# A change to a kernel

A Trainium2 kernel in raw Bass. Each change is traced through the code before it is run; then its result is given, and at the end why.

## The inputs

From the reference program:

~~~python
D_MODEL = 2048
BATCH = 1
SEQ = 256
DEPTH = 1
CHUNK = 64
N_META = 16
LEFT_PAD = CHUNK - N_META
Q_BLOCK = 128
MLA_HEADS = 16
Q_LORA = 512
KV_LORA = 512
QK_NOPE = 128
QK_ROPE = 64
V_HEAD = 128
MLA_WIDTH = MLA_HEADS * V_HEAD
MLA_SCALE = (QK_NOPE + QK_ROPE) ** -0.5
RET_HEADS = 8
RET_DK = 256
RET_DV = 256
RET_WIDTH = RET_HEADS * RET_DV
ROPE_BASE = 10000.0
IN_SIZES = (Q_LORA, KV_LORA, QK_ROPE, RET_HEADS * RET_DK, RET_HEADS * RET_DK, RET_WIDTH, RET_WIDTH, D_MODEL, D_MODEL)
IN_WIDTH = sum(IN_SIZES)
N_GROUPS = 4
EXPERTS_PER_GROUP = 8
N_EXPERTS = N_GROUPS * EXPERTS_PER_GROUP
TOP_K = 2
D_FF_EXPERT = 512
MOE_BLOCK = 128
ALPHA = (2.0 * DEPTH) ** 0.25
BETA = (8.0 * DEPTH) ** -0.25
LN_EPS = 1e-5
kernel_name = 'hybrid_mla_retention_hmoe_deepnorm'
_drawn_inputs = setup_inputs
def setup_inputs(seed: int = 0) -> dict:
    key = jax.random.key(seed)
    ks = jax.random.split(key, 24)
    f32 = jnp.float32
    def nrm(k, shape, scale):
        return jax.random.normal(k, shape, f32) * scale
    return {
        'x': nrm(ks[0], (BATCH, SEQ, D_MODEL), 1.0),
        'meta': nrm(ks[1], (N_META, D_MODEL), 1.0),
        'ln_in_g': 1.0 + nrm(ks[2], (D_MODEL,), 0.02),
        'ln_in_b': nrm(ks[3], (D_MODEL,), 0.02),
        'w_in': nrm(ks[4], (DEPTH, D_MODEL, IN_WIDTH), D_MODEL ** -0.5),
        'w_uq': nrm(ks[5], (DEPTH, Q_LORA, MLA_HEADS * (QK_NOPE + QK_ROPE)), Q_LORA ** -0.5),
        'w_ukv': nrm(ks[6], (DEPTH, KV_LORA, MLA_HEADS * (QK_NOPE + V_HEAD)), KV_LORA ** -0.5),
        'cq_g': 1.0 + nrm(ks[7], (DEPTH, Q_LORA), 0.02),
        'ckv_g': 1.0 + nrm(ks[8], (DEPTH, KV_LORA), 0.02),
        'ret_gn_g': 1.0 + nrm(ks[9], (DEPTH, RET_WIDTH), 0.02),
        'w_pa': nrm(ks[10], (DEPTH, MLA_WIDTH, D_MODEL), BETA * MLA_WIDTH ** -0.5),
        'w_pb': nrm(ks[11], (DEPTH, RET_WIDTH, D_MODEL), BETA * RET_WIDTH ** -0.5),
        'w_out': nrm(ks[12], (DEPTH, D_MODEL, D_MODEL), BETA * D_MODEL ** -0.5),
        'ln1_g': 1.0 + nrm(ks[13], (DEPTH, D_MODEL), 0.02),
        'ln1_b': nrm(ks[14], (DEPTH, D_MODEL), 0.02),
        'w_group': nrm(ks[15], (DEPTH, D_MODEL, N_GROUPS), D_MODEL ** -0.5),
        'b_group': nrm(ks[16], (DEPTH, N_GROUPS), 0.01),
        'w_expert': nrm(ks[17], (DEPTH, D_MODEL, N_EXPERTS), D_MODEL ** -0.5),
        'b_expert': nrm(ks[18], (DEPTH, N_EXPERTS), 0.01),
        'w1': nrm(ks[19], (DEPTH, N_EXPERTS, D_MODEL, D_FF_EXPERT), D_MODEL ** -0.5),
        'w3': nrm(ks[20], (DEPTH, N_EXPERTS, D_MODEL, D_FF_EXPERT), D_MODEL ** -0.5),
        'w2': nrm(ks[21], (DEPTH, N_EXPERTS, D_FF_EXPERT, D_MODEL), BETA * D_FF_EXPERT ** -0.5),
        'ln2_g': 1.0 + nrm(ks[22], (DEPTH, D_MODEL), 0.02),
        'ln2_b': nrm(ks[23], (DEPTH, D_MODEL), 0.02),
    }
def setup_inputs(seed=0):
    import zlib
    import numpy as np
    out = dict(_drawn_inputs(seed))
    spreads = {}
    factors = {'w_uq': 2.671,
     'cq_g': 8.0,
     'ckv_g': 8.0,
     'ret_gn_g': 32.166,
     'b_expert': 16.603,
     'ln2_g': 22.495,
     'ln2_b': 22.981,
     'b_group': 40.806}
    for name, (base, spread) in spreads.items():
        noise = np.random.default_rng([zlib.crc32(name.encode()), seed]).standard_normal(out[name].shape)
        drawn = base * np.exp(spread * noise) if base else spread * noise
        out[name] = __import__('jax').numpy.asarray(drawn.astype(out[name].dtype))
    for name, factor in factors.items():
        out[name] = (out[name] * factor).astype(out[name].dtype)
    return out
~~~

## The kernel

This version passes the check below. Parts that the changes do not touch are left out, as marked.

~~~python
from contextlib import ExitStack
import concourse.bass as bass
from concourse import mybir
F32 = mybir.dt.float32
F32R = mybir.dt.float32r
I32 = mybir.dt.int32
U32 = mybir.dt.uint32
ALU = mybir.AluOpType
ACT = mybir.ActivationFunctionType
AXX = mybir.AxisListType.X
P = 128
D_MODEL = 2048
KD = D_MODEL // P
N_META = 16
SEQ = 256
TT = SEQ // P
# ... lines 17 to 58 left out
        self.eng, self.sem, self.count, self.shift = eng, sem, 0, 0
# ... lines 60 to 68 left out
def moe_trunk(nc, ins, out):
# ... lines 70 to 78 left out
    def sem(name):
        return ctx.enter_context(nc.semaphore(name))
    with ctx:
# ... lines 82 to 84 left out
        hth = place("hth", [P, KD, LT], 98304, F32R)
        htl = place("htl", [P, KD, LT], 115712, F32R)
        oth = place("oth", [P, KD, SEQ], 133120, F32R)
        otl = place("otl", [P, KD, SEQ], 149504, F32R)
        xin = place("xin", [P, TT, D_MODEL], 133120)
        xme = place("xme", [N_META, D_MODEL], 149504)
        mrg = place("mrg", [P, TT, D_MODEL], 165888)
# ... lines 92 to 140 left out
        lngb = place("lngb", [P, 2, KD], K0 + 6336)
        lng, lnb = lngb[:, 0, :], lngb[:, 1, :]
        cg = place("cg", [P, 2, KR], K0 + 6464)
        gng = place("gng", [P, KD], K0 + 6496)
# ... lines 145 to 153 left out
        grow = place("grow", [2 * KD, P], K0 + 7072)
# ... lines 155 to 248 left out
        xh1 = place("xh1", [P, TT, KD, P], 98304, F32R)
        xl1 = place("xl1", [P, TT, KD, P], 114688, F32R)
        xg = place("xg", [P, 2, KD, 2, 2 * SLOTS], 131072, F32R)
        yt = place("yt", [P, KD, SEQ], 115712)
        acc = place("acc", [P, TT, D_MODEL], 32768)
        hx = place("hx", [P, KF, 2 * SLOTS], 163840, F32R)
        hx2 = place("hx2", [P, KF, 2 * SLOTS], 131072, F32R)
        yall = place("yall", [P, 2, D_MODEL], 165888)
        ln1g = place("ln1g", [P, D_MODEL], 191488)
        ln1b = place("ln1b", [P, D_MODEL], 183296)
        wr = place("wr", [P, KD, N_GROUPS + N_EXP], 199680)
        g1t = place("g1t", [P, KD], 201984)
        b1t = place("b1t", [P, KD], 202048)
        gwr = place("gwr", [P, KD, N_GROUPS + N_EXP], 202112)
        wsum = place("wsum", [P, 2, N_GROUPS + N_EXP], 204416)
        wsumb = place("wsumb", [P, 2, N_GROUPS + N_EXP], K0 + 3968)
        lraw = place("lraw", [P, TT, N_GROUPS + N_EXP], K0 + 4256)
        negmu = place("negmu", [P, TT], K0 + 4576)
        yrow = place("yrow", [P, TT, 2, D_MODEL], 0)
        ln2g = place("ln2g", [P, D_MODEL], 196608)
        ln2b = place("ln2b", [P, D_MODEL], 65536)
        M0 = 183296
        ab = place("ab", [P, 2, FF], M0)
        sg = place("sg", [P, 4 * SLOTS], M0 + 4096)
        hv = place("hv", [P, KF, SLOTS], M0 + 5120)
        pg = place("pg", [P, TT, 2 * SLOTS], M0 + 11712, F32R)
        pd = place("pd", [P, TT, 2, 2 * SLOTS], M0 + 7168)
        wdc = place("wdc", [P, TT, 2, 2], M0 + 9216)
        wd = place("wd", [P, TT, N_EXP, 2], M0 + 9248)
        rk_ = place("rk_", [P, TT, N_EXP + 2], M0 + 9760)
        wt = place("wt", [P, TT, N_EXP], M0 + 10048)
        asg = place("asg", [P, TT, N_EXP], M0 + 10304)
        lg = place("lg", [P, TT, N_GROUPS + N_EXP], M0 + 10560)
        r1 = place("r1", [P, TT, N_EXP], M0 + 10848)
        r2 = place("r2", [P, TT, N_EXP], M0 + 11104)
        oh1 = place("oh1", [P, TT, N_EXP], M0 + 11360)
        rs = place("rs", [P, 24], M0 + 11616)
        oh2 = place("oh2", [P, TT, N_EXP], K0 + 4736)
        ohg = place("ohg", [P, TT, N_GROUPS], K0 + 4992)
        eg = place("eg", [P, TT, N_GROUPS], K0 + 5056)
        ex = place("ex", [P, TT, 2], K0 + 5120)
        gmask = place("gmask", [P, TT, N_GROUPS], K0 + 4608)
        slots2 = place("slots2", [P, 2 * SLOTS], K0 + 2560)
        before = place("before", [P, P], K0 + 3072)
        fold = place("fold", [P, SLOTS], K0 + 3584)
        order = place("order", [P, N_EXP], K0 + 3840)
        brt = place("brt", [P, N_GROUPS + N_EXP], K0 + 7616)
        nxf = place("nxf", [1, 4], K0 + 5664)
        nxi = place("nxi", [1, 4], K0 + 5696, I32)
        tokm = place("tokm", [P, TT], K0 + 5152)
        beyond = place("beyond", [P, 1], K0 + 5184)
        dest = place("dest", [P, 2], K0 + 5216, U32)
        wsc = place("wsc", [P, 2], K0 + 5248)
        gscr = nc.dram_tensor("gscr", (2, D_MODEL), F32).ap()
        yscr = nc.dram_tensor("yscr", (SCRATCH_ROWS, D_MODEL), F32).ap()
        s_c2 = sem("s_c2")
        s_tok = sem("s_tok")
        s_h1 = sem("s_h1")
        s_ws = sem("s_ws")
        s_wsp = sem("s_wsp")
        s_wsc = sem("s_wsc")
        s_co = sem("s_co")
# ... lines 311 to 317 stand in the diff
        s_asg = sem("s_asg")
        s_rank = sem("s_rank")
        s_mxr = sem("s_mxr")
        s_mxt = sem("s_mxt")
        s_nx = sem("s_nx")
        s_raw2 = [sem(f"s_raw2_{i}") for i in range(RING2)]
        s_wh2 = sem("s_wh2")
        s_wl2 = sem("s_wl2")
        s_used2 = sem("s_used2")
        s_ac = sem("s_ac")
        s_bc = sem("s_bc")
        s_pd = sem("s_pd")
        s_hm = sem("s_hm")
        s_sg = sem("s_sg")
        s_ha = sem("s_ha")
        s_hb = sem("s_hb")
        s_hp = sem("s_hp")
        s_hxh = sem("s_hxh")
        s_hxl = sem("s_hxl")
        s_pg = sem("s_pg")
        s_gt = sem("s_gt")
        s_xg = sem("s_xg")
        s_yc = sem("s_yc")
        s_yh = sem("s_yh")
        s_ye = [sem(f"s_ye{i}") for i in range(2)]
        s_scat = [sem(f"s_scat{i}") for i in range(2)]
        s_all = sem("s_all")
        s_y = [sem(f"s_y{i}") for i in range(2 * TT)]
        s_ln2 = sem("s_ln2")
        s_fin = sem("s_fin")
        s_next = sem("s_next")
        s_l2 = sem("s_l2")
        s_acc = sem("s_acc")
        s_ln2b = sem("s_ln2b")
        s_sum = sem("s_sum")
        s_mean = sem("s_mean")
        s_sq2 = sem("s_sq2")
        s_res = sem("s_res")
        w1, w3, w2 = ins["w1"][0], ins["w3"][0], ins["w2"][0]
        def split_units(turn, x):
            return (24 - len(XR)) * (turn + x // 24) + X_SPLIT[x % 24]
        def slot2(x):
            return (x + 4) % RING2
        def landed2(turn, x):
            return 16 * (24 // RING2 * turn + (x + 4) // RING2 + (slot2(x) >= 4))
        def done(eng, turn, x):
            eng.wait_ge(s_used2, 24 * turn + x + 1)
        def body(first):
            return [*range(4), *range(4, 20)] if first else [*range(-4, 20)]
        def step(x, first):
            return x if first and x < 4 else x + 4
        G_AT = (4, 6, 8, 10, 16, 18, 20, 22)
        FIRST_BANK = (7, 6, 5, 4, 3, 2, 1, 7)
        G_FIRST = (8, 9, 10, 11, 16, 18, 20, 22)
        LAST_BANK = (0, 1, 6, 7)
        def sync_experts(sp):
            def load(turn, x, src):
# ... lines 375 to 380 left out
                else:
                    if n == RING2:
                        sp.wait_ge(s_h1, TT)
                        sp.wait_ge(s_lg, 1)
# ... lines 385 to 398 left out
                    down(turn, 0, 2 * p - 1)
                up(turn, 4, w3, 2 * p)
                up(turn, 8, w1, 2 * p + 1)
                if last:
                    up(turn, 12, w3, 2 * p + 1)
                    down(turn, 16, 2 * p)
                else:
                    down(turn, 12, 2 * p)
                    up(turn, 16, w3, 2 * p + 1)
            def one_round(turn):
                pair(turn, 0, first=True)
                with sp.Fori(1, PAIRS - 1) as p:
                    pair(turn + p, p)
                pair(turn + PAIRS - 1, PAIRS - 1, last=True)
                down(turn + PAIRS - 1, 20, N_EXP - 1)
            one_round(0)
            sp.wait_ge(s_nx, 1)
            more = sp.value_load(nxi[0:1, 0:1], min_val=0, max_val=ROUNDS - 1)
            with sp.If(more > 0):
                with sp.Fori(0, more) as r:
                    one_round(PAIRS * (r + 1))
            sp.wait_ge(s_all, 1)
            for t in range(TT):
                for r in range(2):
                    sp.dma_start(yrow[:, t, r, :], yscr[SEQ * r + P * t:SEQ * r + P * (t + 1), :]).then_inc(s_y[2 * t + r], 16)
            sp.dma_start(ln2b[:, :], ins["ln2_b"].broadcast_to([P, D_MODEL])).then_inc(s_ln2b, 16)
            rows_out = out[0].rearrange("(t p) d -> p t d", p=P)
            for i in range(2 * TT):
                sp.wait_ge(s_fin, i + 1)
                t, c = i // 2, slice(D_MODEL // 2 * (i % 2), D_MODEL // 2 * (i % 2 + 1))
                sp.dma_start(rows_out[:, t, c], acc[:, t, c]).then_inc(s_res, 16)
            sp.wait_ge(s_res, 16 * 2 * TT)
        def stage_constants(pool):
            pool.wait_ge(s_m, 9)
            for dst, src in ((ln1g[:, :], ins["ln1_g"].broadcast_to([P, D_MODEL])),
                             (ln1b[:, :], ins["ln1_b"].broadcast_to([P, D_MODEL])),
                             (wr[:, :, 0:N_GROUPS], ins["w_group"][0].rearrange("(k p) n -> p k n", p=P)),
                             (wr[:, :, N_GROUPS:], ins["w_expert"][0].rearrange("(k p) n -> p k n", p=P)),
                             (brt[:, 0:N_GROUPS], ins["b_group"].broadcast_to([P, N_GROUPS])),
                             (brt[:, N_GROUPS:], ins["b_expert"].broadcast_to([P, N_EXP])),
                             (slots2[:, :], ins["slots"]), (before[:, :], ins["before"]),
                             (fold[:, :], ins["fold"]), (order[:, :], ins["order"])):
                pool.dma_start(dst, src).then_inc(s_c2, 16)
            for dst, src in ((g1t, ins["ln1_g"]), (b1t, ins["ln1_b"])):
                pool.dma_start(dst[:, :], src.rearrange("a (k p) -> p (a k)", p=P),
                               allow_slow_non_contiguous=True).then_inc(s_c2, 16)
            nc.gpsimd.iota(tokm[:, :], [[P, TT]], -OUTSIDE, 1,
                           allow_small_or_imprecise_dtypes=True).then_inc(s_tok, 1)
        def pool_experts(pool):
            def scatter(filled, par):
                pool.wait_ge(s_h1, TT)
                pool.wait_ge(s_ye[par], filled)
                pool.indirect_dma_start(yscr[:, :], bass.IndirectOffsetOnAxis(dest[0:SLOTS, par:par + 1], 0),
                                        yall[0:SLOTS, par, :], None, bounds_check=SCRATCH_ROWS - 1,
                                        oob_is_err=False).then_inc(s_scat[par], 16)
            def pairs(first, end):
# ... lines 455 to 460 stand in the diff
            with pool.If(more > 0):
                pairs(PAIRS + 1, PAIRS * (more + 1) + 1)
            for par in range(2):
                pool.wait_ge(s_scat[par], 16 * PAIRS * (more + 1))
            nc.gpsimd.tensor_tensor(marks[:, 5:6], half[:, 0:1], half[:, 0:1], ALU.mult).then_inc(s_all, 1)
        def scalar_experts(act):
            def hi(turn, x):
                if x % 24 in XR:
                    return
                act.wait_ge(s_raw2[slot2(x)], landed2(turn, x))
                if isinstance(turn, int) and 24 * turn + x < HELD:
                    act.wait_ge(s_wused, N_UNITS)
                else:
                    done(act, turn, x - HELD)
                nc.scalar.activation(wh2[:, x % HELD, :], raw2[:, slot2(x), :], ACT.Copy).then_inc(s_wh2, 1)
            def gathered(g, par, q, bank=None):
                act.wait_ge(s_gt, 8 * g + q + 1)
                nc.scalar.activation(xg[:, par, 2 * q:2 * q + 2, :, :],
                                     ps[:, bank or 7 - q % 2, :].rearrange("p (k a c) -> p k a c", k=2, a=2),
                                     ACT.Copy).then_inc(s_xg, 1)
            def copy_up(turn, x, j, v):
                done(act, turn, x)
                need(act, s_hm, j)
                nc.scalar.activation(ab[:, v, :], ps[:, v, :], ACT.Copy).then_inc((s_ac, s_bc)[v], 1)
            def sigmoid(j):
                act.wait_ge(s_hm, j + 1)
                nc.scalar.activation(sg[:, :], ps[:, 6, 0:4 * SLOTS], ACT.Sigmoid).then_inc(s_sg, 1)
            def outputs(turn, x, j, par, before_):
                done(act, turn, x)
                need(act, s_scat[par], 16 * before_)
                nc.scalar.activation(yall[0:SLOTS, par, :].rearrange("p (b c) -> p b c", b=4), ps[0:SLOTS, 2:6, :],
                                     ACT.Copy, scale=wsc[0:SLOTS, par:par + 1]).then_inc(s_yc, 1)
            def last_outputs(turn):
                for c in range(2):
                    b = LAST_BANK[2 * c]
                    if c == 0:
                        done(act, turn, 23)
                        need(act, s_scat[1], 16 * turn)
                    h = slice(D_MODEL // 2 * c, D_MODEL // 2 * (c + 1))
                    nc.scalar.activation(yall[0:SLOTS, 1, h].rearrange("p (b c) -> p b c", b=2), ps[0:SLOTS, b:b + 2, :],
                                         ACT.Copy, scale=wsc[0:SLOTS, 1:2]).then_inc((s_yh, s_yc)[c], 1)
            def pair(turn, par, first=False, early=None, last=False):
                for x in body(first):
                    k = step(x, first)
                    if k == 11:
                        copy_up(turn, x, 2 * turn, 1)
                    if k == (19 if last else 23):
                        copy_up(turn, x, 2 * turn + 1, 1)
                    hi(turn, x + HELD)
                    if k == 9 and early:
                        early()
                    if k == 0 and not first:
                        sigmoid(2 * turn - 1)
                    if k == 3:
                        copy_up(turn, x, 2 * turn, 0)
                    if k == 7 and not first:
# ... lines 517 to 528 left out
            def one_round(turn, early=None):
                if not early:
                    for q in range(8):
                        gathered(turn, 0, q)
                    for x in range(HELD):
                        hi(turn, x)
                pair(turn, 0, first=True, early=early)
                pair(turn + 1, 1)
                with act.Fori(1, PAIRS // 2 - 1) as i:
                    pair(turn + 2 * i, 0)
                    pair(turn + 2 * i + 1, 1)
                pair(turn + PAIRS - 2, 0)
                pair(turn + PAIRS - 1, 1, last=True)
                last_outputs(turn + PAIRS - 1)
            def weights_exp():
                for n in range(2):
                    act.wait_ge(s_r1, n + 1)
                    dst = eg if n == 0 else ex
                    nc.scalar.activation(dst[:, :, :], dst[:, :, :], ACT.Exp).then_inc(s_r2, 1)
            hi(0, 0)
            hi(0, 1)
            for t in range(TT):
                act.wait_ge(s_h1, t + 1)
                nc.scalar.activation(xh1[:, t, :, :], mrg[:, t, :].rearrange("q (p k) -> q k p", k=KD),
                                     ACT.Copy).then_inc(s_xh1, 1)
            hi(0, 2)
            hi(0, 3)
            for q in range(8):
                gathered(0, 0, q, FIRST_BANK[q])
            one_round(0, early=weights_exp)
            act.wait_ge(s_nx, 1)
            more = act.value_load(nxi[0:1, 0:1], min_val=0, max_val=ROUNDS - 1)
            with act.If(more > 0):
                with act.Fori(0, more) as r:
                    one_round(PAIRS * (r + 1))
            act.wait_ge(s_acc, 1)
            nc.scalar.activation(yrow[:, 0, 0, :], acc[:, 0, :], ACT.Identity, accum_out=mv[:, 0, 0:1]).then_inc(s_sum, 1)
            act.wait_ge(s_mean, 1)
            nc.scalar.activation(yrow[:, 0, 1, :], acc[:, 0, :], ACT.Square, bias=negmu[:, 0:1],
                                 accum_out=mv[:, 0, 1:2]).then_inc(s_sq2, 1)
        def vector_experts(dve, own):
            for t in range(TT):
                s = nc.vector.bn_aggr(mv[:, t, :], bst[:, t, :, :].rearrange("p a b -> p (a b)"))
            own.after(s)
            nc.vector.tensor_scalar_add(var[:, 0:2], mv[:, 0:2, 1], EPS).then_inc(s_var, 1)
            own.after(nc.vector.tensor_scalar_mul(negmu[:, :], mv[:, 0:2, 0], -1.0))
            dve.wait_ge(s_c2, 16 * 12)
            dve.wait_ge(s_yt, 4)
            for t in range(TT):
                s = nc.vector.scalar_tensor_tensor(mrg[:, t, :], mrg[:, t, :], negmu[:, t:t + 1], ln1g[:, :],
                                                   ALU.add, ALU.mult)
            own.after(s)
            dve.wait_ge(s_rstd, 2 * RET_PAIRS + 4)
            def stream(t):
                nc.vector.scalar_tensor_tensor(mrg[:, t, :], mrg[:, t, :], rstd[:, t:t + 1], ln1b[:, :], ALU.mult,
                                               ALU.add).then_inc(s_h1, 1)
# ... lines 585 to 591 stand in the diff
                dve.wait_ge(s_wh2, split_units(turn, x) + 1)
                nc.vector.tensor_tensor(wl2[:, slot2(x), :], raw2[:, slot2(x), :], wh2[:, x % HELD, :].bitcast(F32),
                                        ALU.subtract).then_inc(s_wl2, 1)
            for t in range(TT):
                stream(t)
            def b3(v, n):
                return v.unsqueeze(2).broadcast_to([P, TT, n])
            def first_max(values, n, oh, tmp, top):
                own.after(nc.vector.tensor_reduce(top, values, AXX, ALU.max))
                own.after(nc.vector.tensor_tensor(tmp, values, b3(top, n), ALU.is_ge))
                own.after(nc.vector.scalar_tensor_tensor(tmp, tmp, -64.0, order[:, 0:n].unsqueeze(1).broadcast_to([P, TT, n]),
                                                         ALU.mult, ALU.add))
                own.after(nc.vector.tensor_reduce(top, tmp, AXX, ALU.min))
                own.after(nc.vector.tensor_tensor(oh, tmp, b3(top, n), ALU.is_equal))
            G, E = N_GROUPS, N_EXP
            dve.wait_ge(s_lg, 1)
            for t in range(TT):
                s = nc.vector.scalar_tensor_tensor(lraw[:, t, :], wsumb[:, 0, :], negmu[:, t:t + 1],
                                                   ps[:, t, 0:G + E], ALU.mult, ALU.add)
            own.after(s)
            for t in range(TT):
                s = nc.vector.scalar_tensor_tensor(lg[:, t, :], lraw[:, t, :], rstd[:, t:t + 1], wsumb[:, 1, :],
                                                   ALU.mult, ALU.add)
            own.after(s)
            gl, el = lg[:, :, 0:G], lg[:, :, G:G + E]
            own.after(nc.vector.tensor_tensor(r1[:, :, 0:G], gl, brt[:, 0:G].unsqueeze(1).broadcast_to([P, TT, G]), ALU.add))
            first_max(r1[:, :, 0:G], G, ohg[:, :, :], r2[:, :, 0:G], rs[:, 0:2])
            own.after(nc.vector.tensor_scalar(gmask[:, :, :], ohg[:, :, :], -1.0, 1e30, ALU.add, ALU.mult))
            own.after(nc.vector.tensor_tensor(r1[:, :, :], el, brt[:, G:G + E].unsqueeze(1).broadcast_to([P, TT, E]), ALU.add))
            r14 = r1[:, :, :].rearrange("p t (g e) -> p t g e", g=G)
            own.after(nc.vector.tensor_tensor(r14, r14, gmask[:, :, :].unsqueeze(3).broadcast_to([P, TT, G, PER_GROUP]), ALU.add))
            first_max(r1[:, :, :], E, oh1[:, :, :], r2[:, :, :], rs[:, 8:10])
            own.after(nc.vector.scalar_tensor_tensor(r1[:, :, :], oh1[:, :, :], -4e30, r1[:, :, :], ALU.mult, ALU.add))
            first_max(r1[:, :, :], E, oh2[:, :, :], r2[:, :, :], rs[:, 8:10])
            nc.vector.tensor_tensor(asg[:, :, :], oh1[:, :, :], oh2[:, :, :], ALU.add).then_inc(s_asg, 1)
            dve.wait_ge(s_asg, 1)
            own.after(nc.vector.tensor_scalar(r1[:, :, :], asg[:, :, :], -1000.0, 1000.0, ALU.mult, ALU.add))
            dve.wait_ge(s_rank, 1)
            pr = ps[:, 6:8, 0:E]
            own.after(nc.vector.tensor_tensor(rk_[:, :, 0:E], pr, r1[:, :, :], ALU.add))
            own.after(nc.vector.tensor_scalar_add(rk_[:, :, E:E + 2], rk_[:, :, 0:2], -float(SLOTS)))
            def gather_matrix(g, col):
                need(dve, s_gt, 8 * g)
                slots = slots2[:, :].rearrange("p (a s) -> p a s", a=2).unsqueeze(1).broadcast_to([P, TT, 2, SLOTS])
                ranks = rk_[:, :, bass.ds(col, 2)].unsqueeze(3).broadcast_to([P, TT, 2, SLOTS])
                nc.vector.tensor_tensor(pg[:, :, :].rearrange("p t (a s) -> p t a s", a=2), slots, ranks,
                                        ALU.is_equal).then_inc(s_pg, 1)
# ... lines 639 to 646 stand in the diff
                own.after(nc.vector.tensor_reduce(rs[:, 2:4], gl, AXX, ALU.max))
                nc.vector.tensor_tensor(eg[:, :, :], gl, b3(rs[:, 2:4], G), ALU.subtract).then_inc(s_r1, 1)
                dve.wait_ge(s_mxr, 1)
                for k, oh in enumerate((oh1, oh2)):
                    own.after(nc.vector.tensor_tensor(r2[:, :, :], oh[:, :, :], el, ALU.mult))
                    own.after(nc.vector.tensor_reduce(rs[:, 10 + 2 * k:12 + 2 * k], r2[:, :, :], AXX, ALU.add))
                own.after(nc.vector.tensor_tensor(rs[:, 14:16], rs[:, 10:12], rs[:, 12:14], ALU.max))
                nc.vector.tensor_tensor(ex[:, :, 0], rs[:, 10:12], rs[:, 14:16], ALU.subtract)
                nc.vector.tensor_tensor(ex[:, :, 1], rs[:, 12:14], rs[:, 14:16], ALU.subtract).then_inc(s_r1, 1)
            def combine_weights():
                dve.wait_ge(s_mxt, 1)
                own.after(nc.vector.tensor_reduce(nxf[:, 0:1], ps[0:1, 5, 0:P], AXX, ALU.max))
                own.after(nc.vector.tensor_scalar(nxf[:, 1:2], nxf[:, 0:1], float(SLOTS), None, ALU.is_gt))
                own.after(nc.vector.scalar_tensor_tensor(nxf[:, 2:3], nxf[:, 0:1], float(2 * SLOTS), nxf[:, 1:2], ALU.is_gt, ALU.add))
                own.after(nc.vector.scalar_tensor_tensor(nxf[:, 3:4], nxf[:, 0:1], float(3 * SLOTS), nxf[:, 2:3], ALU.is_gt, ALU.add))
                nc.vector.tensor_copy(nxi[:, 0:1], nxf[:, 3:4]).then_inc(s_nx, 1)
                dve.wait_ge(s_r2, 2)
                own.after(nc.vector.tensor_reduce(rs[:, 4:6], eg[:, :, :], AXX, ALU.add))
                own.after(nc.vector.tensor_tensor(r2[:, :, 0:G], eg[:, :, :], ohg[:, :, :], ALU.mult))
                own.after(nc.vector.tensor_reduce(rs[:, 6:8], r2[:, :, 0:G], AXX, ALU.add))
                own.after(nc.vector.reciprocal(rs[:, 4:6], rs[:, 4:6]))
                own.after(nc.vector.tensor_tensor(rs[:, 6:8], rs[:, 6:8], rs[:, 4:6], ALU.mult))
                own.after(nc.vector.tensor_tensor(rs[:, 16:18], ex[:, :, 0], ex[:, :, 1], ALU.add))
                own.after(nc.vector.reciprocal(rs[:, 16:18], rs[:, 16:18]))
                own.after(nc.vector.tensor_tensor(rs[:, 16:18], rs[:, 16:18], rs[:, 6:8], ALU.mult))
                own.after(nc.vector.tensor_tensor(ex[:, :, :], ex[:, :, :], b3(rs[:, 16:18], 2), ALU.mult))
                own.after(nc.vector.tensor_tensor(wt[:, :, :], oh1[:, :, :], ex[:, :, 0:1].broadcast_to([P, TT, E]), ALU.mult))
                own.after(nc.vector.tensor_tensor(r2[:, :, :], oh2[:, :, :], ex[:, :, 1:2].broadcast_to([P, TT, E]), ALU.mult))
                own.after(nc.vector.tensor_tensor(wd[:, :, :, 0], wt[:, :, :], r2[:, :, :], ALU.add))
                dve.wait_ge(s_tok, 1)
                own.after(nc.vector.scalar_tensor_tensor(wd[:, :, :, 1], oh2[:, :, :], float(SEQ),
                                                         tokm[:, :].unsqueeze(2).broadcast_to([P, TT, E]),
                                                         ALU.mult, ALU.add))
                own.after(nc.vector.memset(beyond[:, :], float(OUTSIDE)))
            def select(turn, p):
                need(dve, s_hm, 2 * turn)
                slots = slots2[:, :].unsqueeze(1).unsqueeze(1).broadcast_to([P, TT, 2, 2 * SLOTS])
                ranks = rk_[:, :, bass.ds(2 * p, 2)].unsqueeze(3).broadcast_to([P, TT, 2, 2 * SLOTS])
                nc.vector.tensor_tensor(pd[:, :, :, :], slots, ranks, ALU.is_equal)
                nc.vector.tensor_copy(wdc[:, :, :, :], wd[:, :, bass.ds(2 * p, 2), :]).then_inc(s_pd, 1)
            def hidden(j, par, before_):
                product(j, par, before_)
                hidden_split(j)
            def product(j, par, before_):
                dve.wait_ge(s_sg, j + 1)
                a = ps[:, 6, 0:4 * SLOTS].rearrange("p (f s) -> p f s", f=KF)
                b = ps[:, 6, 4 * SLOTS:8 * SLOTS].rearrange("p (f s) -> p f s", f=KF)
                nc.vector.tensor_tensor(hv[:, :, :], a, sg[:, :].rearrange("p (f s) -> p f s", f=KF),
                                        ALU.mult).then_inc(s_ha, 1)
                need(dve, s_scat[par], 16 * before_)
                nc.vector.tensor_copy(wsc[:, par:par + 1], ps[:, 7, 0:1])
                nc.vector.tensor_tensor(dest[:, par:par + 1], ps[:, 7, 1:2], beyond[:, :], ALU.add)
                dve.wait_ge(s_ha, j + 1)
                nc.vector.tensor_tensor(hv[:, :, :], hv[:, :, :], b, ALU.mult).then_inc(s_hp, 1)
            def hidden_split(j, to=hx):
                dve.wait_ge(s_hp, j + 1)
                nc.vector.tensor_scalar_mul(to[:, :, 0:SLOTS], hv[:, :, :], 1.0).then_inc(s_hxh, 1)
                dve.wait_ge(s_hxh, j + 1)
                nc.vector.tensor_tensor(to[:, :, SLOTS:2 * SLOTS], hv[:, :, :], to[:, :, 0:SLOTS].bitcast(F32),
                                        ALU.subtract).then_inc(s_hxl, 1)
# ... lines 707 to 760 left out
            for t in range(TT):
                s = nc.vector.tensor_tensor(acc[:, t, :].rearrange("q (p k) -> q k p", k=KD), xh1[:, t, :, :].bitcast(F32),
                                            xl1[:, t, :, :].bitcast(F32), ALU.add)
# ... lines 764 to 803 left out
        def tensor_experts(pe, turn_stream, logits):
# ... lines 805 to 816 left out
            def gather(g, q, *waits):
# ... lines 818 to 822 left out
                for b in range(2):
                    for h, src in enumerate((xh1, xl1)):
# ... lines 825 to 829 left out
            def first_gather(q, h, tiles_):
                bank = ps[:, FIRST_BANK[q], :].rearrange("p (k a h s) -> p k a h s", k=2, a=2, h=2)
                for b in range(2):
                    for t in tiles_:
                        m = nc.tensor.matmul(bank[:, b, :, h, :], (xh1, xl1)[h][:, t, 2 * q + b, :],
# ... lines 835 to 887 left out
                        nc.tensor.transpose(ps[0:1, 5, 0:P], rs[:, 18:19], ident[:, :]).then_inc(s_mxt, 1)
                    if k == 16 and early:
                        pe.wait_ge(s_nx, 1)
                    if k == 4:
                        pe.wait_ge(s_hxl, j)
                        pe.wait_ge(s_ye[0], turn)
                    if k == 8:
                        need(pe, s_bc, j)
                    if k == 12:
                        pe.wait_ge(s_ac, j + 1)
                    if k == (20 if last else 16):
                        pe.wait_ge(s_hxl, j + 1)
                        need(pe, s_ye[1], turn)
                    if k == (16 if last else 20):
                        pe.wait_ge(s_bc, j + 1)
                    u = k % 4
                    if k < 4:
                        up(turn, x, u, 0, par, 0)
                    elif k < 8 or (20 <= k if last else 16 <= k < 20):
                        down(turn, x, u)
                    elif k < 12:
                        up(turn, x, u, 1, par, 0)
                    elif k < 16:
                        up(turn, x, u, 0, par, 1)
                    else:
                        up(turn, x, u, 1, par, 1)
                    if k == 0 and not first:
                        mix(turn - 1, j - 1, 1)
                    if k == 12:
                        mix(turn, j, 0, (s_hp, j) if last else (s_xg, 8 * (turn + 1) + 4))
                    if k == 20 and last:
                        mix(turn, j + 1, 1, (s_hp, j + 1))
                    for q in range(8):
                        if k == (G_FIRST if first else G_AT)[q] and not last:
                            gather(turn + 1, q, *([(s_hp, j if q < 2 else j + 1)] if q in (0, 1, 4, 5) else []))
            def one_round(turn, early=False):
                if not early:
                    for q in range(8):
                        gather(turn, q)
                pair(turn, 0, first=True, early=early)
                pair(turn + 1, 1)
                with pe.Fori(1, PAIRS // 2 - 1) as i:
                    pair(turn + 2 * i, 0)
                    pair(turn + 2 * i + 1, 1)
                pair(turn + PAIRS - 2, 0)
                pair(turn + PAIRS - 1, 1, last=True)
                last = turn + PAIRS - 1
                pe.wait_ge(s_hxl, 2 * last + 2)
                pe.wait_ge(s_hp, 2 * last + 2)
                for c in range(KF):
                    down(last, 20 + c, c, LAST_BANK, hx2)
                for par in range(2):
                    pe.wait_ge(s_ye[par], last + 1)
            keep_warm(3)
            pe.wait_ge(s_pg, 1)
            pe.wait_ge(s_mxr, 1)
            pe.wait_ge(s_xh1, TT)
# ... lines 945 to 951 stand in the diff
            for h in range(2):
                first_gather(7, h, (0, 1))
            one_round(0, early=True)
            more = pe.value_load(nxi[0:1, 0:1], min_val=0, max_val=ROUNDS - 1)
            with pe.If(more > 0):
                with pe.Fori(0, more) as r:
                    one_round(PAIRS * (r + 1))
        block = ctx.enter_context(nc.Block())
        def unit_width(n):
            return 384 if N_Q <= n < N_GA else 512
        def more_loads(n):
            split = {N_KR: 1, **{N_Q + g: 2 for g in range(MLA_PAIRS)}}
            return sum(m for x, m in split.items() if x <= n and x % RING1 == n % RING1)
        @block.sync
        def _(sp):
            def load(n, turn, dst, src):
                need(sp, s_wused, n - RING1 + 1 + 4 * turn if n >= RING1 or not isinstance(turn, int) or turn else 0)
                sp.dma_start(dst, src).then_inc(s_raw[n % RING1], 16)
            def job(n, turn, w, c0):
                for u in range(4):
                    load(n + u, turn, unit_view(raw1, (n + u) % RING1), rows(w, u, c0))
            sp.dma_start(xme[:, :], ins["meta"]).then_inc(s_x[TT], 16)
            for t in range(TT):
                sp.dma_start(xin[:, t, :], ins["x"][0, P * t:P * (t + 1), :]).then_inc(s_x[t], 16)
            for c in range(2):
                sp.dma_start(unit_view(raw1, 0)[:, 2 * c:2 * c + 2, :],
                             rows(w_in, 0, C_CKV)[:, 2 * c:2 * c + 2, :]).then_inc((s_first, s_raw[0])[c], 16)
            for u in range(1, 4):
                load(N_CKV + u, 0, unit_view(raw1, u), rows(w_in, u, C_CKV))
            sp.wait_ge(s_gc0, 1)
            sp.dma_start(gscr.rearrange("a (k p) -> (a k) p", p=P), grow[:, :]).then_inc(s_gst, 16)
            job(N_CQ, 0, w_in, C_CQ)
            need(sp, s_wused, N_KR - RING1 + 1)
            kr_dst = raw1[:, N_KR % RING1, :].rearrange("p (k n) -> p k n", k=KD)
            kr_src = w_in[:, C_KR:C_KR + ROPE].rearrange("(k p) n -> p k n", p=P)
            sp.dma_start(kr_dst[:, :, 0:ROPE], kr_src).then_inc(s_raw[N_KR % RING1], 16)
            sp.dma_start(kr_dst[:, :, ROPE:2 * ROPE], kr_src).then_inc(s_raw[N_KR % RING1], 16)
            for g in range(MLA_PAIRS):
                load(N_KV + g, 0, unit_view(raw1, (N_KV + g) % RING1), rows(w_ukv, 0, 512 * g))
            for g in range(MLA_PAIRS):
                n = N_Q + g
                sp.wait_ge(s_wused, n - RING1 + 1)
                dst = unit_view(raw1, n % RING1, 384)
                src = rows(w_uq, 0, 384 * g, 384)
                head = NOPE + ROPE
                for to, at, width in ((0, 0, head), (head + ROPE, head, NOPE), (head, head + NOPE, ROPE)):
                    sp.dma_start(dst[:, :, to:to + width], src[:, :, at:at + width]).then_inc(s_raw[n % RING1], 16)
            with sp.Fori(1, 4 + 1) as i:
                job(N_GA, i - 1, w_in, C_GA + 512 * i - 512)
            with sp.Fori(1, 4 + 1) as i:
                job(N_PA, i - 1, w_pa, 512 * i - 512)
            sp.wait_ge(s_oa, H_MLA + 1)
            sp.dma_start(decay[:, :, :], ins["decay"]).then_inc(s_dec, 16)
            sp.dma_start(decay_m[:, :, :], ins["decay_m"]).then_inc(s_dec, 16)
            with sp.Fori(1, RET_PAIRS + 1) as i:
                for j, c in enumerate((C_RK, C_RQ, C_RV, C_RG)):
                    job(N_RET + 4 * j, 4 * (i - 1), w_in, c + 512 * i - 512)
# ... lines 1009 to 1021 left out
        def _(act):
# ... lines 1023 to 1071 left out
            def sigmoid_a(c):
                act.wait_ge(s_wused, N_GA + 4 * (c + 1))
                b = 2 * (c % 2)
                nc.scalar.activation(mrg[:, :, 512 * c:512 * (c + 1)], ps[:, b:b + 2, :], ACT.Sigmoid).then_inc(s_g, 1)
# ... lines 1076 to 1082 left out
            nc.scalar.activation(grow[:, :], ps[0:2 * KD, 7, 0:P], ACT.Copy).then_inc(s_gc0, 1)
# ... lines 1084 to 1171 left out
            for b in range(KD):
# ... lines 1173 to 1186 left out
        def _(dve):
            own = Chain(dve, s_dve)
            def lo(n, turn=0):
                dve.wait_ge(s_wh, n + 1 + 4 * turn)
                c = 4 * unit_width(n)
                nc.vector.tensor_tensor(wl[:, n % RING1, 0:c], raw1[:, n % RING1, 0:c],
                                        wh[:, n % RING1, 0:c].bitcast(F32), ALU.subtract).then_inc(s_wl, 1)
# ... lines 1194 to 1210 left out
            for c in range(2):
                h = slice(D_MODEL // 2 * c, D_MODEL // 2 * (c + 1))
                nc.vector.tensor_scalar(xin[:, 1, h], xin[:, 1, h], mv[:, 1, 0:1], rstd[:, 1:2], ALU.subtract,
                                        ALU.mult).then_inc(s_xn, 1)
            def split_input(b):
# ... lines 1216 to 1218 left out
                nc.vector.tensor_tensor(htl[:, b, :], ht_tmp[:, b % 4, :], hth[:, b, :].bitcast(F32),
                                        ALU.subtract).then_inc(s_hl, 1)
            for c in range(2):
# ... lines 1222 to 1226 left out
                nc.vector.tensor_tensor(wl[:, 0, h], raw1[:, 0, h], wh[:, 0, h].bitcast(F32),
                                        ALU.subtract).then_inc((s_wl0, s_wl)[c], 1)
# ... lines 1229 to 1244 left out
            def latent_lo(j, count):
# ... lines 1246 to 1248 left out
                nc.vector.tensor_tensor(l[:, :, c:LT], csq[:, j, :, c:LT], h[:, :, c:LT].bitcast(F32),
                                        ALU.subtract).then_inc(s_cl, 1)
# ... lines 1251 to 1284 left out
            def store_head(h):
# ... lines 1286 to 1288 left out
                nc.vector.tensor_tensor(otl[:, h, :], src, oth[:, h, :].bitcast(F32), ALU.subtract).then_inc(s_oa, 1)
            def merge_a(c):
                dve.wait_ge(s_wused, N_PA + 4 * (c + 1))
                dve.wait_ge(s_g, c + 2)
                b, dst = 2 * (c % 2), mrg[:, :, 512 * c:512 * (c + 1)]
# ... lines 1294 to 1343 left out
            def merge_b(turn):
                dve.wait_ge(s_wused, N_GB + 8 * (turn + 1))
                dst = mrg[:, :, bass.ds(512 * turn, 512)]
# ... lines 1347 to 1356 left out
            def rope(dst, banks, width, c0, done):
# ... lines 1358 to 1363 left out
                nc.vector.tensor_tensor(dst[:, :, 0, :], dst[:, :, 0, :], ta, ALU.subtract)
# ... lines 1365 to 1388 left out
            def head_norm(g, a):
# ... lines 1390 to 1392 left out
                for t in range(TT):
                    s = nc.vector.tensor_scalar(onat[:, a, t, :], ps[:, 6 + a, DK * t:DK * (t + 1)],
                                                gmv[:, a, t, 0:1], rstd[:, 2 * a + t:2 * a + t + 1],
                                                ALU.subtract, ALU.mult)
# ... lines 1397 to 1399 left out
            def store_retained(g, a):
# ... lines 1401 to 1408 left out
                nc.vector.tensor_tensor(otl[:, blk, :], obt[:, :, :], oth[:, blk, :].bitcast(F32),
                                        ALU.subtract).then_inc(s_ob, 1)
# ... lines 1411 to 1452 left out
            for b in range(KD):
                dve.wait_ge(s_mth, b + 1)
                nc.vector.tensor_tensor(otl[:, b, :], ps[:, b % 8, 0:SEQ], oth[:, b, :].bitcast(F32),
                                        ALU.subtract).then_inc(s_mtl, 1)
# ... lines 1457 to 1468 left out
            def copy_out(j):
                dve.wait_ge(s_wused, N_OUT + 4 * (j + 1))
                c = slice(512 * j, 512 * (j + 1))
                for t in range(TT):
                    nc.vector.scalar_tensor_tensor(mrg[:, t, c], xr[:, t, c], ALPHA, ps[:, 2 * j + t, :], ALU.mult,
                                                   ALU.add).then_inc(s_co, 1)
                for t in range(TT):
                    dve.wait_ge(s_co, 2 * j + t + 1)
                    s = nc.vector.bn_stats(bst[:, t, j, :], mrg[:, t, c])
                own.after(s)
            def router_sums():
                G = N_GROUPS + N_EXP
                dve.wait_ge(s_c2, 16 * 12)
                for c, v in ((1, b1t), (0, g1t)):
                    own.after(nc.vector.tensor_tensor(gwr[:, :, :], wr[:, :, :],
                                                      v[:, :].unsqueeze(2).broadcast_to([P, KD, G]), ALU.mult))
# ... lines 1485 to 1529 left out
        def _(pe):
# ... lines 1531 to 1572 left out
            def turn_second(b):
                pe.wait_ge(s_xn, 1 if b < KD // 2 else 2)
# ... lines 1575 to 1585 left out
            nc.tensor.transpose(ps[0:2 * KD, 7, 0:P], lngb[:, :, :].rearrange("p a k -> p (a k)"),
# ... lines 1587 to 1604 left out
            for k in range(KD):
                for j, (w, s) in enumerate(((wh, hth), (wh, htl), (wl, hth))):
                    m = nc.tensor.matmul(ps[:, 4, 0:LT], w[:, N_KR % RING1, P * k:P * (k + 1)], s[:, k, :],
                                         start=k == 0 and j == 0, stop=k == KD - 1 and j == 2)
# ... lines 1609 to 1834 left out
            for b in range(KD):
                need(pe, s_mtl, b - 7)
                for t in range(TT):
                    m = nc.tensor.transpose(ps[:, b % 8, P * t:P * (t + 1)], mrg[:, t, P * b:P * (b + 1)],
                                            ident[:, :])
                m.then_inc(s_mt, 1)
            pe.wait_ge(s_mtl, KD)
            def turn_stream(j):
                pe.wait_ge(s_co, 2 * j + 2)
                for t in range(TT):
                    for b in range(4):
                        m = nc.tensor.transpose(ps[:, 2 * j + b // 2, SEQ * (b % 2) + P * t:SEQ * (b % 2) + P * (t + 1)],
                                                mrg[:, t, 512 * j + P * b:512 * j + P * (b + 1)], ident[:, :])
                m.then_inc(s_yt, 1)
            def logits(j):
                pe.wait_ge(s_ytc, j + 1)
                for t in range(TT):
                    for b in range(4 * j, 4 * j + 4):
                        m = nc.tensor.matmul(ps[:, t, 0:N_GROUPS + N_EXP], yt[:, b, P * t:P * (t + 1)], gwr[:, b, :],
                                             start=b == 0, stop=b == KD - 1, skip_group_check=True)
                if j == 3:
                    m.then_inc(s_lg, 1)
# ... lines 1857 to 1937 left out
~~~

## The check

Each version is built for the chip and then run in the instruction-level simulator with its race detector on. The run must end, and the outputs must be finite and agree with the reference within bounds. A version can fail by a data race, a semaphore race, a deadlock, NaN or inf, wrong values, a read of memory that it has not written, or a refusal by the build. The simulator fills memory that was never written with NaN and refuses most reads of bytes that still belong to an earlier tile.

## Change 1, to the kernel above

~~~diff
--- before.py
+++ after.py
@@ -311,7 +311,7 @@
         s_yt = sem("s_yt")
         s_ytc = sem("s_ytc")
         s_xh1 = sem("s_xh1")
-        s_xl1 = sem("s_xl1")
+        s_xl1 = [sem(f"s_xl1_{t}") for t in range(TT)]
         s_lg = sem("s_lg")
         s_r1 = sem("s_r1")
         s_r2 = sem("s_r2")
@@ -455,6 +455,9 @@
                 with pool.Fori(first, end) as p:
                     scatter(p, 0)
                     scatter(p, 1)
+            pool.wait_ge(s_xh1, 1)
+            nc.gpsimd.tensor_tensor(xl1[:, 0, :, :], mrg[:, 0, :].rearrange("q (p k) -> q k p", k=KD),
+                                    xh1[:, 0, :, :].bitcast(F32), ALU.subtract).then_inc(s_xl1[0], 1)
             pairs(1, PAIRS + 1)
             pool.wait_ge(s_nx, 1)
             more = pool.value_load(nxi[0:1, 0:1], min_val=0, max_val=ROUNDS - 1)
@@ -585,7 +588,7 @@
             def stream_rest(t):
                 dve.wait_ge(s_xh1, t + 1)
                 nc.vector.tensor_tensor(xl1[:, t, :, :], mrg[:, t, :].rearrange("q (p k) -> q k p", k=KD),
-                                        xh1[:, t, :, :].bitcast(F32), ALU.subtract).then_inc(s_xl1, 1)
+                                        xh1[:, t, :, :].bitcast(F32), ALU.subtract).then_inc(s_xl1[t], 1)
             def lo(turn, x):
                 if x % 24 in XR:
                     return
@@ -639,8 +642,7 @@
             gather_matrix(0, 0)
             own.after(nc.vector.scalar_tensor_tensor(r2[:, :, :], pr, 1.0, asg[:, :, :], ALU.add, ALU.mult))
             nc.vector.tensor_reduce(rs[:, 18:19], r2[:, :, :].rearrange("p t e -> p (t e)"), AXX, ALU.max).then_inc(s_mxr, 1)
-            for t in range(TT):
-                stream_rest(t)
+            stream_rest(1)
             for x in range(HELD):
                 lo(0, x)
             def exponents():
@@ -945,7 +947,7 @@
             for q in range(7):
                 first_gather(q, 0, (0, 1))
             for t in range(TT):
-                pe.wait_ge(s_xl1, t + 1)
+                pe.wait_ge(s_xl1[t], 1)
                 for q in range(7):
                     first_gather(q, 1, (t,))
             pe.wait_ge(s_xg, 1)
~~~

### Trace

1. The hunks in order:
   - `s_xl1` becomes two semaphores.
   - The Pool queue gains a wait on `s_xh1` and a subtract from `mrg[:, 0]` and `xh1[:, 0]` into `xl1[:, 0]`, which increments `s_xl1[0]`.
   - `stream_rest(t)` increments `s_xl1[t]`.
   - The vector queue runs only `stream_rest(1)`.
   - The tensor queue waits `s_xl1[t]` at 1 for each t.

2. Semaphore counts. `s_xl1[0]` is met only by the Pool subtract and `s_xl1[1]` only by `stream_rest(1)`. Each is incremented once and waited for at 1. With two producing engines, one shared counter could have been met by either; the split removes that. No printed line still uses `s_xl1` as a single semaphore.

3. Can the Pool wait block a cycle? `s_xh1` reaches 1 from the scalar copy after `act.wait_ge(s_h1, t + 1)`, and `s_h1` comes from `stream(t)` on the vector queue. That needs the twelve `s_c2` loads, which Pool issues in `stage_constants`, and nothing from the expert scatters. Provided the constants and any other Pool work that `stream(0)` waits for are issued first, as their use implies, there is no cycle.

4. Operand legality. All three operands are in SBUF, so the rule in the Trainium skill's PSUM page that GpSimd cannot touch PSUM is kept. The shapes are [128, 16, 128] for output and both inputs; the `mrg` view steps 1 over k and 16 over p. Dim 0 remains the partition. The operation and output type match the former vector instruction.

5. Inputs of the new subtract. `mrg[:, 0]` is final after `stream(0)`, and `xh1[:, 0]` after the scalar copy; `s_xh1 >= 1` covers both. `yall` at 165888 later reuses `mrg`. Its first write waits for `done`, which depends on matmuls, gathers and hence `s_xl1[0]`. That reuse is ordered.

6. Output bytes. One t of `xl1` is 16 * 128 * 4 = 8192 bytes, so the Pool writes 114688 to 122880. `yt` starts at 115712 with 256 * 4 = 1024 bytes per block. Blocks 0 to 6 occupy 115712 to 122880, all under the new write. Block 7 starts exactly at 122880. `xl1[:, 1]` covers blocks 7 onward.

7. Who reads `yt`? `logits(j)` has matmuls with `yt[:, b, ...]` for b from 4j to 4j + 3. Thus `logits(0)` reads blocks 0 to 3 and `logits(1)` reads 4 to 7. Inside `logits`, their end is signalled only by `m.then_inc(s_lg, 1)` at j == 3.
   In the old code the write followed `dve.wait_ge(s_lg, 1)` on the vector queue. That wait covered every block. `stream_rest(1)` still comes after it.

8. Does the Pool inherit that wait? Its chain is `s_xh1 >= 1`, then `s_h1 >= 1`, then `stream(0)`. In the vector code `stream(t)` runs before `dve.wait_ge(s_lg, 1)`. The waits ahead of it are `s_c2`, `s_yt` at 4 and `s_rstd`. So `s_lg` is not in the chain.

9. Could `s_yt` at 4 cover the readers? It means `turn_stream(3)` has finished. The Trainium skill's TensorE page states that matmuls complete in program order, so `logits(0)` and `logits(1)` would be covered if both are issued before `turn_stream(3)`. The call order of `turn_stream` and `logits` is left out. If either early `logits` call follows `turn_stream(3)`, the Pool subtract writes `yt` blocks while the matmuls may still read them. The printed waits do not close this.

10. Readers of the new result. `first_gather(q, 1, (0,))` follows `s_xl1[0]`, and the later gathers follow it on the tensor queue. The `acc` addition reads `xl1` on the vector queue; its call site is left out, but after an expert product it would follow `s_sg`, `s_hm` and the gathers. This concern is weaker.

11. Weighing. Counts, legality, inputs and `xl1` consumers hold. The riskiest access is the early write over `yt` blocks 0 to 6, which lost its `s_lg` guard; only an unseen issue order could replace it. The forecast is a data race between the Pool write of `xl1[:, 0]` and the logits matmuls reading `yt`, with a substantial chance that interleaved logits calls make it safe.

Verdict before the run: it fails with a data race (chance of passing: 42 in 100).

### Result

The version failed with a data race.

~~~text
RaceCondition: Single-core race (core 0)
WRITE(xl1_125) without proper synchronization with prior op READ(yt_127) which is PE instruction #6328, but this WRITE is only synchronized with PE instructions through #6327.
Prior Instruction I-11371 :  PE Matmult wait:S[s_ytc]>=1 out=[dt.float32@ps_set:[[4096, 128], [1, 36]]] in=[dt.float32@gwr_137_set:[[576, 128], [1, 36]], dt.float32@yt_127_set:[[4096, 128], [1, 128]]] start_tensor_calc=True stop_tensor_calc=False tile_size=(128, 128) tile_position=(0, 0) 
Current Instruction I-6317 :  PL TensorTensor wait:S[s_xh1]>=1 out=[dt.float32r@xl1_125_set:[[4096, 128], [1, 2048]]] in=[dt.float32@mrg_58_set:[[4096, 128], [1, 16], [16, 128]], dt.float32@xh1_124_set:[[4096, 128], [1, 2048]]] op=AluOpType.subtract  update:S[s_xl1_0]++1
~~~

## Trying a fix

Steps 6 to 9 found this fault. `I-6317` is the Pool write of `xl1_125`, waiting only on `s_xh1`; `I-11371` is a PE Matmult in `logits` reading `yt_127`, #6328, while the write is synchronized through #6327. The Pool queue needs its own `s_lg` wait.

~~~diff
--- before.py
+++ after.py
@@ -456,4 +456,5 @@
                     scatter(p, 0)
                     scatter(p, 1)
+            pool.wait_ge(s_lg, 1)
             pool.wait_ge(s_xh1, 1)
             nc.gpsimd.tensor_tensor(xl1[:, 0, :, :], mrg[:, 0, :].rearrange("q (p k) -> q k p", k=KD),
~~~

`s_lg` is incremented once, by the last matmul of `logits(3)`, so a wait at 1 orders the Pool write after every read of `yt`, as the vector wait did before the change. Nothing that `logits` needs appears to follow the wait on the Pool queue, so a deadlock is unlikely. The remaining risk is a left-out later access to `xl1[:, 0]` or `mrg[:, 0]` that relied on vector order; the gathers on the tensor queue should order it. Chance of passing: 88 in 100.

The patched version passed the check.

The pass confirms that the added `pool.wait_ge(s_lg, 1)` cures the fault; the patched version was not run on a chip. The subtract stays on the Pool queue but can no longer overlap the logits matmuls, including `logits(2)` and `logits(3)`, which read none of blocks 0 to 6. A new semaphore on the last matmul of `logits(1)` would be a narrower place. Which left-out later accesses relied on vector order remains unseen.

## Why change 1 failed

A writer must be ordered behind every reader of the bytes it reuses, and a wait for its inputs does not by itself supply that. The rule comes from the code and the detector's message. Before the change, `dve.wait_ge(s_lg, 1)` stood ahead of `stream_rest(0)` on the vector queue. A chip could be harmed too (not run): the Trainium skill's overview page says engines run in parallel and synchronise only through semaphores, so routing logits could be computed from overwritten activations.

The trace in hindsight. The forecast was right, by the real cause. Steps 6 to 8 decided it. One false statement, in step 6: "`xl1[:, 1]` covers blocks 7 onward". It spans 122880 to 131072, blocks 7 to 14; block 15 is 131072 to 132096, outside it. The verdict does not use this. Step 9 left open the omitted call order; the message settles that the named matmul lies past what the write's waits cover. Step 3 presumed that the constants are issued first, and step 10 left the `acc` call site open; both rested on left-out lines, and the patched version's pass reports no failure in either.

To carry over. When an instruction moves to another engine's queue, list the waits and the accesses that stood earlier on its old queue and check each against every buffer placed over its output bytes. A wait for its inputs need not cover the old readers of those bytes.
